# A change to a kernel

A Trainium2 kernel in Tile. Each change is traced through the code before it is run; then its result is given, and at the end why.

## The inputs

From the reference program:

~~~python
D_MODEL = 1024
BATCH = 1
SEQ = 256
DEPTH = 2
DEC_BATCH = 1
DEC_SEQ = 1024
PAST_LEN = 256
GRID_W = 64
N_EVEN = (DEPTH + 1) // 2
N_ODD = DEPTH // 2
A_WIDTH = D_MODEL // 2
A_HEADS = 4
A_HEAD_DIM = A_WIDTH // A_HEADS
A_HALF = A_HEAD_DIM // 2
B_WIDTH = D_MODEL - A_WIDTH
B_HEAD = 64
B_HEADS = B_WIDTH // B_HEAD
LORA_W = 64
LORA_A = 64
LORA_G = 128
IN_B = 3 * B_WIDTH + 2 * LORA_W + 2 * LORA_A + LORA_G
IN_EVEN = 3 * A_WIDTH + IN_B
C_GROUPS = 8
C_GROUP_DIM = D_MODEL // C_GROUPS
D_FF = 2816
ROPE_BASE = 10000.0
Q_BLOCK = 128
RMS_EPS = 1e-6
LNX_EPS = 64e-5
kernel_name = "hybrid_diffattn_rwkv7_fnet_prefix_step"
_drawn_inputs = setup_inputs
def setup_inputs(seed: int = 0) -> dict:
    key = jax.random.key(seed)
    ks = jax.random.split(key, 32)
    D = D_MODEL
    def nrm(k, shape, s):
        return jax.random.normal(k, shape, jnp.float32) * s
    return {
        "x_prompt": nrm(ks[0], (BATCH, SEQ, D), 1.0),
        "x_sample": nrm(ks[1], (DEC_BATCH, DEC_SEQ, D), 1.0),
        "cache_k": nrm(ks[2], (DEC_BATCH, N_EVEN, PAST_LEN, A_HEADS, A_HEAD_DIM), 1.0),
        "cache_v": nrm(ks[3], (DEC_BATCH, N_EVEN, PAST_LEN, A_HEADS, A_HEAD_DIM), 1.0),
        "state_wkv": nrm(ks[4], (DEC_BATCH, N_EVEN, 2, B_HEADS, B_HEAD, B_HEAD), 0.5),
        "c": nrm(ks[5], (DEC_BATCH, D), 1.0),
        "c_ctx": nrm(ks[6], (D,), 1.0),
        "w_ada": nrm(ks[7], (DEPTH, D, 6 * D), 0.5 * D ** -0.5),
        "b_ada": nrm(ks[8], (DEPTH, 6 * D), 0.02),
        "norm_gains": 1.0 + nrm(ks[9], (DEPTH, 4, D), 0.05),
        "w_in_even": nrm(ks[10], (N_EVEN, D, IN_EVEN), D ** -0.5),
        "w_out_even": nrm(ks[11], (N_EVEN, D, D), D ** -0.5),
        "diff_lambda": nrm(ks[12], (N_EVEN, 4, A_HALF), 0.1),
        "diff_subln": 1.0 + nrm(ks[13], (N_EVEN, A_HEAD_DIM), 0.05),
        "rwkv_shift_mu": jax.random.uniform(ks[14], (N_EVEN, 2, IN_B), jnp.float32, 0.0, 0.5),
        "rwkv_w0": jax.random.uniform(ks[15], (N_EVEN, 2, B_WIDTH), jnp.float32, -6.0, -1.0),
        "rwkv_w2": nrm(ks[16], (N_EVEN, 2, LORA_W, B_WIDTH), 0.1),
        "rwkv_a0": nrm(ks[17], (N_EVEN, 2, B_WIDTH), 0.1),
        "rwkv_a2": nrm(ks[18], (N_EVEN, 2, LORA_A, B_WIDTH), 0.1),
        "rwkv_g2": nrm(ks[19], (N_EVEN, LORA_G, B_WIDTH), LORA_G ** -0.5),
        "rwkv_kvec": jnp.array([0.85, 1.0, 0.0], jnp.float32)[None, :, None]
        + nrm(ks[20], (N_EVEN, 3, B_WIDTH), 0.1),
        "rwkv_lnx": jnp.array([1.0, 0.0], jnp.float32)[None, :, None]
        + nrm(ks[21], (N_EVEN, 2, B_WIDTH), 0.05),
        "w_out_odd": nrm(ks[22], (N_ODD, D, D), D ** -0.5),
        "w_ffn_in": nrm(ks[23], (DEPTH, D, 2 * D_FF), D ** -0.5),
        "ffn_conv": nrm(ks[24], (DEPTH, 3, D_FF), 3 ** -0.5),
        "ffn_conv_b": nrm(ks[25], (DEPTH, D_FF), 0.02),
        "w_ffn_out": nrm(ks[26], (DEPTH, D_FF, D), D_FF ** -0.5),
    }
def setup_inputs(seed=0):
    import zlib
    import numpy as np
    out = dict(_drawn_inputs(seed))
    spreads = {}
    factors = {'state_wkv': 172.436,
     'diff_lambda': 4.247,
     'diff_subln': 47.337,
     'ffn_conv_b': 7.766,
     'cache_k': 2.971,
     'rwkv_g2': 3.425,
     'rwkv_lnx': 4.596}
    for name, (base, spread) in spreads.items():
        noise = np.random.default_rng([zlib.crc32(name.encode()), seed]).standard_normal(out[name].shape)
        drawn = base * np.exp(spread * noise) if base else spread * noise
        out[name] = __import__('jax').numpy.asarray(drawn.astype(out[name].dtype))
    for name, factor in factors.items():
        out[name] = (out[name] * factor).astype(out[name].dtype)
    return out
~~~

## The kernel

This version passes the check below. Parts that the changes do not touch are left out, as marked.

~~~python
import math
from contextlib import ExitStack
import numpy as np
import concourse.bass as bass
import concourse.tile as tile
from concourse import mybir
from concourse._compat import with_exitstack
F32 = mybir.dt.float32
F32R = mybir.dt.float32r
AF = mybir.ActivationFunctionType
ALU = mybir.AluOpType
AX = mybir.AxisListType
PSUM = bass.MemoryType.PSUM
D = 1024
LS, LP = 1024, 256
T = LS + LP
# ... lines 17 to 24 left out
C = 64
QB = 6
NC_S, NC_P = LS // C, LP // C
# ... lines 28 to 30 left out
def host_tables():
# ... lines 32 to 51 left out
    inv = (f32(10000.0) ** (-np.arange(16, dtype=f32) / f32(16))).astype(f32)
    row = np.repeat(np.arange(rows, dtype=f32), 64)
    col = np.tile(np.arange(64, dtype=f32), rows)
    ang = np.concatenate([row[:, None] * inv, col[:, None] * inv], axis=-1).astype(f32)
# ... lines 56 to 58 left out
    t["rcos"] = cos[:, fr].T
    t["rsin"] = sin[:, fr].T * np.where(ch % 2 == 0, -1.0, 1.0)[:, None]
# ... lines 61 to 86 left out
def hybrid_step(ctx: ExitStack, tc: tile.TileContext, i: dict, o: dict):
    nc = tc.nc
    def pool(stack, name, bufs=1, space=None, side=None):
        kw = {"space": space} if space is not None else {}
        if side is not None:
# ... lines 92 to 94 left out
    x_d = [tc.dram_tile([T, D], F32, name=f"x_d{j}") for j in range(3)]
    wor_d = tc.dram_tile([8, 63, D], F32, name="wor_d")
    fb_d = tc.dram_tile([15, 128, T], F32, name="fb_d")
    q_d = tc.dram_tile([NH, 128, T], F32, name="q_d")
    k_d = tc.dram_tile([NH, 128, T], F32, name="k_d")
    v_d = tc.dram_tile([T, 512], F32, name="v_d")
    yab_d = tc.dram_tile([D, T], F32, name="yab_d")
# ... lines 102 to 110 left out
    def rsqrt(out, ss, scale, eps, pl, n, rows=128):
# ... lines 112 to 115 left out
        half = eps_c[:rows, 0:1].to_broadcast([rows, n]) if n > 1 else eps_c[:rows, 0:1]
# ... lines 117 to 146 left out
    def ada_steps(l, j, wp, pp, tag, nb, kn, wb, sb):
# ... lines 148 to 171 left out
        bc = lambda t: t.unsqueeze(1).to_broadcast([128, 2, 4])
# ... lines 173 to 177 left out
        if gi is not None:
# ... lines 179 to 198 left out
    def hparts(pl, n):
        return [[pl.tile([128, n], F32R, name=f"h{q}{k}_{n}") for q in "hl"] for k in range(KD)]
    def hpairs(sample, prompt):
        return [tuple(zip(*st)) for st in zip(sample, prompt)]
    def x_rows(src, t0, n):
        if src is None:
            return i["x_sample"][0, t0:t0 + n] if t0 < LS else i["x_prompt"][0, t0 - LS:t0 - LS + n]
        return src[t0:t0 + n]
    def norm_h(pl, tags, pp, tag, nb, src, chunks, hh, A, B):
        tx, tj, tt = tags
        nx = 0
        for t0, n in chunks:
# ... lines 211 to 224 left out
            for k in range(KD):
# ... lines 226 to 229 left out
                nc.scalar.activation(
                    hi, ps[:, :n], AF.Identity, bias=B[:, cnd, k:k + 1], scale=A[:, cnd, k:k + 1]
                )
                t = pl.tile([128, 512], F32, tag=tt[0], bufs=tt[1], name="nt")
                nc.vector.tensor_scalar(
                    out=t[:, :n], in0=ps[:, :n], scalar1=A[:, cnd, k:k + 1], scalar2=B[:, cnd, k:k + 1],
# ... lines 236 to 245 left out
    def norm_tile(pl, tt, pp, tag, nb, xs, t0, hh, A, B):
        cnd = 0 if t0 < LS else 1
        for k0 in range(0, KD, 4):
# ... lines 249 to 252 left out
            for e in range(4):
                k = k0 + e
                hi, lo = hcols(hh[k], 0, t0, 128), hcols(hh[k], 1, t0, 128)
                nc.scalar.activation(
                    hi, ps[:, e, :], AF.Identity, bias=B[:, cnd, k:k + 1], scale=A[:, cnd, k:k + 1]
                )
                nc.vector.tensor_scalar(
                    out=t[:, e, :], in0=ps[:, e, :], scalar1=A[:, cnd, k:k + 1], scalar2=B[:, cnd, k:k + 1],
# ... lines 261 to 282 left out
    with ExitStack() as st:
# ... lines 284 to 293 left out
        with ExitStack() as st2:
# ... lines 295 to 297 left out
            for _ in ada_blocks([(0, j) for j in (2, 3, 0, 1)], xp, pp, "t", 3, 2, 6, 2):
                pass
            A = mod_cols(0, 1)
            B = mod_cols(0, 0)
            norm_h(xp, ([("nx", 6)], ("njk", 1), ("nt", 2)), pp, "t", 3, None, CH, hh, A, B)
# ... lines 303 to 320 left out
        with ExitStack() as st2:
            wp = pool(st2, "wp")
            pp = pool(st2, "pp", space=PSUM)
            for cb in range(4):
# ... lines 325 to 334 left out
                if cb % 2 == 1:
                    for ti in range(T // 128):
# ... lines 337 to 352 left out
        with ExitStack() as st2:
# ... lines 354 to 362 left out
            def do_qk(h, dst, col):
                pss = proj_cm(pp, col + h * 128)
                x = wp.tile([128, T], F32, tag="qx", bufs=2, name="qx")
# ... lines 366 to 377 left out
                if dst is k_d:
# ... lines 379 to 386 left out
            def do_fb(ti):
                pss = proj_cm(pp, 1536 + ti * 128)
                fp = wp.tile([128, T + 4], F32, tag="fpad", bufs=2, name="fpad")
                nc.gpsimd.memset(fp[:, 0:1], 0.0)
                nc.gpsimd.memset(fp[:, LS + 1:LS + 3], 0.0)
                nc.gpsimd.memset(fp[:, T + 3:T + 4], 0.0)
# ... lines 393 to 395 left out
                f = wp.tile([128, T + 2], F32, tag="fsh", bufs=2, name="fsh")
                nc.vector.tensor_scalar(
                    out=f, in0=fp[:, 1:T + 3], scalar1=mc[:, ti:ti + 1], scalar2=None, op0=ALU.mult
                )
                nc.vector.scalar_tensor_tensor(
                    out=f, in0=fp[:, 0:T + 2], scalar=mu[:, 0, ti:ti + 1], in1=f, op0=ALU.mult, op1=ALU.add
                )
                nc.vector.scalar_tensor_tensor(
                    out=f, in0=fp[:, 2:T + 4], scalar=mu[:, 1, ti:ti + 1], in1=f, op0=ALU.mult, op1=ALU.add
# ... lines 405 to 410 left out
                nc.gpsimd.dma_start(out=fb_d[ti, :, LS:T], in_=f[:, LS + 2:T + 2])
# ... lines 412 to 428 left out
            def attn_tiles(h, ks, vt, nk, q0, nq):
                nch = [(n0, min(512, nk - n0)) for n0 in range(0, nk, 512)]
                nj = len(nch)
                for t0 in range(q0, q0 + nq, 128):
# ... lines 433 to 460 left out
                    b3 = lambda t: t.unsqueeze(2).to_broadcast([128, 2, nj])
# ... lines 462 to 482 left out
                    for kb in range(nk // 128):
                        nc.tensor.matmul(
                            pv, lhsT=wt[:, kb, :], rhs=vt[:, kb, :], start=(kb == 0), stop=(kb == nk // 128 - 1)
# ... lines 486 to 508 left out
            def attn_head(h):
                hs = slice(h * 128, (h + 1) * 128)
                ks = [at.tile([128, 1280], F32R, tag=f"ks{m}", name="ks") for m in range(2)]
                vt = at.tile([128, 10, 128], F32, tag="vt", name="av")
                key_stack(ks, h, 0, LS, 256)
                nc.sync.dma_start(
                    out=vt[:, 0:2, :], in_=i["cache_v"][0, 0, :, h, :].rearrange("(a p) d -> p a d", p=128)
                )
                nc.sync.dma_start(out=vt[:, 2:10, :], in_=v_d[0:LS, hs].rearrange("(a p) d -> p a d", p=128))
# ... lines 518 to 526 left out
                yield from attn_tiles(h, ks, vt, 1280, 0, LS)
                ks = [at.tile([128, 1280], F32R, tag=f"ks{m}", name="ksp") for m in range(2)]
                vt = at.tile([128, 10, 128], F32, tag="vt", name="avp")
                key_stack(ks, h, LS, LP, 0)
                nc.sync.dma_start(out=vt[:, 0:2, :], in_=v_d[LS:T, hs].rearrange("(a p) d -> p a d", p=128))
                yield from attn_tiles(h, ks, vt, 256, LS, LP)
# ... lines 533 to 539 left out
            for n, f in enumerate(todo):
                if n >= n0:
                    for _ in range((n + 1 - n0) * 40 // (len(todo) - n0) - (n - n0) * 40 // (len(todo) - n0)):
                        next(tiles)
                f()
            for _ in tiles:
                pass
    with ExitStack() as st:
        rc = pool(st, "rc")
        rw = pool(st, "rw")
        pp = pool(st, "pp2", space=PSUM)
        mk = [rc.tile([128, 128], F32, name=f"mk{d}") for d in range(2)]
        bones = rc.tile([128, 2], F32, name="bones")
        for t_, src in (
            (mk[0], i["mf"]), (mk[1], i["mb"]), (bones, i["bones"]),
        ):
            nc.gpsimd.dma_start(out=t_, in_=src)
        kv = rc.tile([128, 3, 4], F32, name="kv")
        wa0 = rc.tile([128, 2, 2, 4], F32, name="wa0")
        for j in range(3):
            nc.gpsimd.dma_start(out=kv[:, j, :], in_=i["rwkv_kvec"][0, j].rearrange("(k p) -> p k", p=128))
        for d in range(2):
            nc.gpsimd.dma_start(out=wa0[:, 0, d, :], in_=i["rwkv_w0"][0, d].rearrange("(k p) -> p k", p=128))
            nc.gpsimd.dma_start(out=wa0[:, 1, d, :], in_=i["rwkv_a0"][0, d].rearrange("(k p) -> p k", p=128))
        nc.vector.tensor_scalar(out=wa0, in0=wa0, scalar1=0.5, scalar2=None, op0=ALU.mult)
        kv1h = rc.tile([128, 2, 4], F32, name="kv1h")
        nc.vector.tensor_scalar(out=kv1h[:, 0, :], in0=kv[:, 1, :], scalar1=0.5, scalar2=None, op0=ALU.mult)
        nc.vector.tensor_scalar(
            out=kv1h[:, 1, :], in0=kv[:, 1, :], scalar1=-0.5, scalar2=1.0, op0=ALU.mult, op1=ALU.add
        )
        bonk = rc.tile([128, 4, 2], F32, name="bonk")
        for p in range(4):
            nc.vector.tensor_scalar(out=bonk[:, p, :], in0=bones, scalar1=kv[:, 2, p:p + 1], scalar2=None, op0=ALU.mult)
        cmask = rc.tile([128, 256], F32, name="cmask")
        nc.gpsimd.memset(cmask, 1.0)
        nc.gpsimd.memset(cmask.rearrange("p (c s) -> p c s", s=C)[:, :, 0:1], 0.0)
        sbd = [[rc.tile([128, 128], F32, name=f"sbd{d}{j}") for j in range(4)] for d in range(2)]
        for d in range(2):
            for j in range(4):
                nc.gpsimd.memset(sbd[d][j], 0.0)
        bds = [rc.tile([128, 4, 2, 128], F32, name=f"bd{j}") for j in range(2)]
        tzs = [[rc.tile([128, 4, 2, 64], F32, name=f"tz{d}{j}") for j in range(2)] for d in range(2)]
        for t_ in bds + tzs[0] + tzs[1]:
            nc.gpsimd.memset(t_, 0.0)
        nw = [0, 0, [0, 0]]
        ada = ada_blocks(
# ... lines 586 to 596 stand in the diff
        jobs.append([(p, LS) for p in range(4)])
        c3 = lambda t: t.rearrange("p (c s) -> p c s", s=C)
        fl = lambda t: t.rearrange("p a b -> p (a b)")
        def head_sums(src, wt, out, acc):
            ps = pp.tile([128, NTP, 2], F32, tag="g", bufs=2, name="hs_ps")
            for j in range(NTP):
                nc.tensor.matmul(ps[:, j, :], lhsT=src[:, j * 128:(j + 1) * 128], rhs=wt, start=True, stop=True)
            if acc is None:
                nc.vector.tensor_copy(out, ps)
            else:
                nc.vector.tensor_tensor(out=out, in0=ps, in1=acc, op=ALU.add)
        def flips(n, src):
            ps = pp.tile([128, 4, 128], F32, tag="g", bufs=2, name="fl_ps")
            for j in range(n):
                nc.tensor.transpose(ps[:, j, :], src(j), ident)
            return ps[:, 0:n, :]
        def lora(p, d, src, w, which, out):
            ps = pp.tile([128, NP], F32, tag="lo", bufs=LOB, name="lora_ps")
            nc.tensor.matmul(ps, lhsT=w[HS[d], which, :], rhs=src[HS[d], which, :], start=True, stop=True)
            nc.scalar.activation(out, ps, AF.Tanh, bias=wa0[:, which, d, p:p + 1], scale=0.5)
        def piece_prep(J, j):
            p, t0 = J["pcs"][j]
            j0 = NTP * j
            if J.get("wp") != p:
                J["wp"] = p
                J["w"] = rw.tile([128, 2, 128], F32, tag="w2", bufs=2, name="w2")
                for e, nm in enumerate(("rwkv_w2", "rwkv_a2")):
                    for d in range(2):
                        nc.sync.dma_start(out=J["w"][HS[d], e, :], in_=i[nm][0, d, :, p * 128:(p + 1) * 128])
            r = rw.tile([128, NP], F32, tag="r", bufs=4, name="r")
            k = rw.tile([128, NP], F32, tag="k", bufs=4, name="k")
            v = rw.tile([128, NP], F32, tag="tmp", bufs=2, name="v")
            nc.sync.dma_start(out=k, in_=fb_d[4 + p, :, t0:t0 + NP])
            nc.sync.dma_start(out=v, in_=fb_d[8 + p, :, t0:t0 + NP])
            nc.sync.dma_start(out=r, in_=fb_d[p, :, t0:t0 + NP])
            sq = rw.tile([128, NP], F32, tag="tmp", bufs=2, name="sq")
            nc.scalar.activation(sq, k, AF.Square, scale=kv[:, 0, p:p + 1])
            ss = rw.tile([128, NTP, 2], F32, tag="kk_ss", name="kk_ss")
            head_sums(sq, bones, ss, None)
            nc.scalar.copy(J["vt"][:, j0:j0 + NTP, :], flips(NTP, lambda e: v[:, e * 128:(e + 1) * 128]))
            rs = rw.tile([128, NTP, 2], F32, tag="kk_rs", name="kk_rs")
            rsqrt(fl(rs), fl(ss), 1.0, 1e-12, rw, 2 * NTP)
            rsx = rw.tile([128, NTP, 2, 64], F32, tag="tmp", bufs=2, name="rsx")
            nc.vector.tensor_scalar(
                out=rsx, in0=rs.unsqueeze(3).to_broadcast([128, NTP, 2, 64]), scalar1=0.5, scalar2=None, op0=ALU.mult
            )
            kkh = rw.tile([128, NP], F32, tag="kkh", bufs=4, name="kkh")
            nc.vector.scalar_tensor_tensor(
                out=kkh, in0=k, scalar=kv[:, 0, p:p + 1], in1=fl(flips(NTP, lambda e: fl(rsx[:, e]))),
# ... lines 646 to 648 left out
        def unit_values(J, d, j):
# ... lines 650 to 655 left out
            kr = U["kr"] = rw.tile([128, NCP, 2, C], F32, tag=f"kr{d}", bufs=QB, name="kr")
# ... lines 657 to 662 left out
            e1 = rw.tile([128, NCP, C + 1], F32, tag="e1", bufs=2, name="e1")
# ... lines 664 to 667 left out
            if d == 0:
                nc.gpsimd.memset(e1[:, :, 0:1], 1.0)
                nc.scalar.activation(e1[:, :, 1:C + 1], sc, AF.Exp, scale=-0.5 * KAPPA)
                nc.scalar.activation(c3(e2), sc, AF.Exp, scale=0.5 * KAPPA)
                ea, er, wc = e1[:, :, 0:C], e1[:, :, 1:C + 1], C
            else:
                nc.vector.tensor_scalar(
                    out=e1[:, :, 0:1], in0=sc[:, :, C - 1:C], scalar1=-1.0, scalar2=None, op0=ALU.mult
                )
                nc.vector.tensor_tensor(
                    out=e1[:, :, 1:C + 1], in0=sc, in1=sc[:, :, C - 1:C].to_broadcast([128, NCP, C]),
                    op=ALU.subtract,
                )
                nc.scalar.activation(c3(e2), e1[:, :, 0:C], AF.Exp, scale=-0.5 * KAPPA)
                nc.scalar.activation(e1, e1, AF.Exp, scale=0.5 * KAPPA)
                ea, er, wc = e1[:, :, 1:C + 1], e1[:, :, 0:C], 0
            nc.vector.tensor_copy(wcol, e1[:, :, wc:wc + 1])
            bk = rw.tile([128, NCP, 2, C], F32, tag="bkk", bufs=2, name="bk")
# ... lines 686 to 700 left out
            nc.gpsimd.tensor_tensor(
                out=bkw, in0=bk.rearrange("p c a s -> p c (a s)"), in1=wcol.to_broadcast([128, NCP, 128]), op=ALU.mult
# ... lines 703 to 709 left out
        def unit_products(J, d, j):
# ... lines 711 to 713 left out
            msk = mk[d].unsqueeze(1).to_broadcast([128, 4, 128])
            pss = [pp.tile([128, NCP, 128], F32, tag="g", bufs=2, name="G_ps") for _ in range(2)]
# ... lines 716 to 727 left out
            bon = J["bon"][:, NTP * j:NTP * (j + 1)]
            head_sums(ta, bonk[:, J["pcs"][j][0], :], bon, bon if j in J["seen"] else None)
# ... lines 730 to 733 left out
        def job_new(jn):
            J = dict(pcs=jobs[jn], P=jn == 4, u=[[None] * 4, [None] * 4], sh={}, seen=set())
            J["l"] = rw.tile([128, 32, 32], F32, tag="ix", name="il")
            J["vt"] = rw.tile([128, NT, 128], F32, tag="vt", bufs=2, name="vt")
            J["bon"] = rw.tile([128, NT, 2], F32, tag="bon", bufs=2, name="bon")
            if not J["P"]:
                J["si"] = rw.tile([64, 2, 2, 64], F32, tag="si", bufs=1, name="si")
                for d in range(2):
                    nc.sync.dma_start(
                        out=J["si"][:, d], in_=i["state_wkv"][0, 0, d, 2 * jn:2 * jn + 2].rearrange("h i j -> i h j")
                    )
            return J
        def job_prep(J):
            units = [(d, 3 - j if d and not J["P"] else j) for j in range(4) for d in range(2)]
            for n, (d, je) in enumerate(units):
                if n == 4:
                    unit_products(J, *units[3])
                    yield
                if je not in J["sh"]:
                    piece_prep(J, je)
                unit_values(J, d, je)
                yield
                if n not in (0, 4):
                    unit_products(J, *units[n - 1])
                    yield
            unit_products(J, *units[-1])
            yield
        def inverses(J):
            nn = rw.tile([128, 32, 32], F32, tag="nn", name="nn")
            nc.vector.transpose(nn[0:64].rearrange("p s t -> p t s"), J["l"][0:64])
            nc.vector.transpose(nn[64:128], J["l"][64:128])
            x = rw.tile([128, 32, 32], F32, tag="ix", name="x")
            xf = x.rearrange("p s t -> p (s t)")
            nc.gpsimd.memset(xf, 0.0)
            nc.gpsimd.memset(xf[:, 0:1024:33], 1.0)
            for kk in range(31):
                nt, ns = 31 - kk, kk + 1
                tm = rw.tile([128, 256], F32, tag="tm", name="tm")
                tmv = tm[:, 0:ns * nt].rearrange("p (s t) -> p s t", t=nt)
                nc.vector.tensor_tensor(
                    out=tmv, in0=nn[:, kk:kk + 1, kk + 1:32].to_broadcast([128, ns, nt]),
                    in1=x[:, 0:ns, kk:kk + 1].to_broadcast([128, ns, nt]), op=ALU.mult,
                )
                nc.vector.tensor_tensor(out=x[:, 0:ns, kk + 1:32], in0=x[:, 0:ns, kk + 1:32], in1=tmv, op=ALU.add)
                if kk % 4 == 3:
                    yield
            xn = rw.tile([128, 32, 32], F32, tag="nn", name="xn")
            xt = rw.tile([128, 32, 32], F32, tag="t2", name="xt")
            nc.vector.transpose(xt, x)
            nc.vector.transpose(xn, x.rearrange("p s t -> p t s"))
            nc.scalar.copy(xn[0:32], xt[64:96])
            yield
            savt = rw.tile([128, NT, 2, 128], F32, tag="sav", bufs=1, name="sav")
            nc.vector.tensor_copy(savt[64:128, :, 0, :], J["vt"][0:64])
            nc.scalar.copy(savt[64:128, :, 1, :], J["vt"][64:128])
            J["sav"] = savt.rearrange("p a b s -> p (a b) s")
            J["x"] = xn, xt
            yield
        def transforms(J):
            sav = J["sav"]
            xn, xt = J["x"]
            for j in range(4):
                for d in range(2):
                    je = 3 - j if d and not J["P"] else j
                    f0, s0 = 32 * d, 32 * (1 - d)
                    fr, sr = slice(f0, f0 + 32), slice(s0, s0 + 32)
                    src, tn = ((xt, xn), (xn, xn))[d]
                    g, gv = J["u"][d][je]["g"], J["u"][d][je]["gv"]
                    nw[2][d] = 1 - nw[2][d]
                    tz = tzs[d][nw[2][d]]
                    tv = tz.rearrange("p c h s -> p (c h) s")
                    n0, nn_ = 2 * NCP * je, 2 * NCP
                    for b in range(2):
                        bs, ls = slice(32 * b, 32 * b + 32), slice(64 * d + 32 * b, 64 * d + 32 * b + 32)
                        nc.scalar.copy(tv[bs, :, bs], src[ls, :, n0:n0 + nn_].rearrange("s t n -> s n t"))
                    ps = pp.tile([64, 2 * NCP, 32], F32, tag="g", bufs=2, name="mq_ps")
                    qs = rw.tile([64, 2 * NCP, 32], F32, tag="ob", bufs=2, name="mqs")
                    for n in range(nn_):
                        nc.tensor.matmul(ps[sr, n, :], lhsT=gv[fr, n, sr], rhs=tv[fr, n, fr], start=True, stop=True)
                    nc.scalar.copy(qs[sr], ps[sr])
                    ps = pp.tile([64, 2 * NCP, 32], F32, tag="g", bufs=2, name="ms_ps")
                    for n in range(nn_):
                        nc.tensor.matmul(ps[sr, n, :], lhsT=tn[sr, :, n0 + n], rhs=qs[sr, n, :], start=True, stop=True)
                    nc.scalar.copy(tv[sr, :, fr], ps[sr])
                    pv = pp.tile([64, NCP, 2, 64], F32, tag="g", bufs=2, name="gv_ps")
                    for c in range(NCP):
                        for h in range(2):
                            nc.tensor.matmul(
                                pv[:, c, h, :], lhsT=g[64:128, c, h, 0:64], rhs=sav[64:128, NCP * je + c, HS[h]],
                                start=True, stop=True,
                            )
                    for c in range(0, NCP, 2):
                        ps = pp.tile([64, 2, 2, 128], F32, tag="g", bufs=2, name="tb_ps")
                        for e in range(2):
                            for h in range(2):
                                nc.tensor.matmul(
                                    ps[:, e, h, :], lhsT=tz[:, c + e, h, :], rhs=g[:, c + e, h, 64:192],
                                    start=True, stop=True,
                                )
                        nc.scalar.copy(g[0:64, c:c + 2, :, 64:192], ps)
# ... lines 834 to 846 stand in the diff
                    [(4 * e + (j if d == 0 else 3 - j), e, j == 0, False)
                     for q in range(0, 4, 2) for j in range(4) for e in (q, q + 1)] for d in range(2)
                ]
            else:
                steps = [[(j if d == 0 else NCJ - 1 - j, 0, False, j == NCJ - 1) for j in range(NCJ)]
                         for d in range(2)]
            S, nxt = [{}, {}], [0, 0]
            unit = lambda d, c: (J["u"][d][c // NCP], c % NCP)
            def state(d):
                nxt[d] = (nxt[d] + 1) % 4
                return sbd[d][nxt[d]]
            if not J["P"]:
                for d in range(2):
                    ps = pp.tile([128, 64], F32, tag="g", bufs=2, name="si_ps")
                    nc.tensor.transpose(ps, J["si"][:, d].rearrange("i h j -> i (h j)"), ident[0:64, 0:64])
                    S[d][0] = state(d)
                    for h in HS:
# ... lines 864 to 869 stand in the diff
                    U, cl = unit(d, c)
                    if e % 2:
                        chs[d] = pp.tile([128, 192], F32, tag="g", bufs=2, name="ch")
                    else:
                        chs[d] = pp.tile([128, 192], F32, tag=f"ch{d}", name="ch")
                    if not zero:
                        nc.tensor.matmul(chs[d][0:64, 0:128], lhsT=U["kr"][:, cl, 0, :], rhs=S[d][e], start=True, stop=True)
                for d in range(2):
                    c, e, zero, last = steps[d][j]
                    U, cl = unit(d, c)
                    gu = U["g"][0:64, cl, :, 0:64]
                    su = sav[0:64, c, :].rearrange("p (h s) -> p h s", s=64)
                    if zero:
                        nc.vector.tensor_scalar(out=su, in0=gu, scalar1=-1.0, scalar2=None, op0=ALU.mult)
                    else:
                        nc.vector.scalar_tensor_tensor(
                            out=su, in0=chs[d][0:64, 0:128].rearrange("p (h s) -> p h s", s=64), scalar=-1.0, in1=gu,
                            op0=ALU.mult, op1=ALU.subtract,
                        )
                for d in range(2):
                    c, e, zero, last = steps[d][j]
                    U, cl = unit(d, c)
                    if last:
                        continue
                    for h in range(2):
                        nc.tensor.matmul(
                            chs[d][HS[h], 128:192], lhsT=U["g"][:, cl, h, 128:192], rhs=sav[:, c, HS[h]],
                            start=True, stop=True,
                        )
                for d in range(2):
                    c, e, zero, last = steps[d][j]
                    U, cl = unit(d, c)
                    old[d] = S[d].get(e)
                    if last:
                        continue
                    S[d][e] = state(d)
                    for h in HS:
                        if zero:
                            nc.vector.tensor_copy(S[d][e][h, h], chs[d][h, 128:192])
                        else:
                            nc.vector.scalar_tensor_tensor(
                                out=S[d][e][h, h], in0=old[d][h, h], scalar=U["wcol"][h, cl], in1=chs[d][h, 128:192],
                                op0=ALU.mult, op1=ALU.add,
                            )
                for d in range(2):
                    c, e, zero, last = steps[d][j]
# ... lines 916 to 919 left out
                    if not zero:
                        nc.tensor.matmul(y, lhsT=U["kr"][:, cl, 1, :], rhs=old[d], start=True, stop=False)
# ... lines 922 to 926 left out
                    if j % 8 == 7:
                        c0 = 4 * (c // 8)
                        yo = J["y"][:, c0:c0 + 4, :]
                        if (j < 8 or J["P"]) and not (J["P"] and d):
# ... lines 931 to 933 left out
                    if J["P"] and j % 8 >= 6:
# ... lines 935 to 943 left out
        def job_post(J):
            y = J["y"]
            yv = y.rearrange("p a (h s) -> p (a h) s", s=64)
            mean = rw.tile([128, 2 * NT], F32, tag="ln_m", name="ln_m")
            var = rw.tile([128, 2 * NT], F32, tag="ln_v", name="ln_v")
            rs = rw.tile([128, 2 * NT], F32, tag="ln_r", name="ln_r")
            bc = lambda t: t.unsqueeze(2).to_broadcast([128, 2 * NT, 64])
            nc.vector.reduce_sum(mean, yv, axis=AX.X)
            nc.vector.tensor_scalar(out=mean, in0=mean, scalar1=1.0 / 64, scalar2=None, op0=ALU.mult)
            nc.vector.tensor_tensor(out=yv, in0=yv, in1=bc(mean), op=ALU.subtract)
            for a in range(0, 2 * NT, NT):
                sq = pp.tile([128, NT, 64], F32, tag="g", bufs=2, name="sq_ps")
                nc.scalar.activation(sq, yv[:, a:a + NT], AF.Square)
                nc.vector.reduce_sum(var[:, a:a + NT], sq, axis=AX.X)
            rsqrt(rs, var, 1.0 / 64, LNX_EPS, rw, 2 * NT)
            nc.vector.tensor_tensor(out=yv, in0=yv, in1=bc(rs), op=ALU.mult)
            pl = None
            for j, (p, t0) in enumerate(J["pcs"]):
                if p != pl:
                    pl = p
                    lnx = rw.tile([128, 2, 128], F32, tag="lnx", name="lnx")
                    g2 = rw.tile([128, 128], F32, tag="g2", name="g2")
                    nc.sync.dma_start(out=g2, in_=i["rwkv_g2"][0, :, p * 128:(p + 1) * 128])
                    for a in range(2):
                        nc.sync.dma_start(
                            out=lnx[:, a, :], in_=i["rwkv_lnx"][0, a, p * 128:(p + 1) * 128].partition_broadcast(128)
                        )
                j0 = NTP * j
                lv = lambda a: lnx[:, a, :].unsqueeze(1).to_broadcast([128, NTP, 128])
                ys, ts = y[:, j0:j0 + NTP, :], J["vb"][:, j0:j0 + NTP, :]
                nc.vector.tensor_tensor(out=ys, in0=ys, in1=lv(0), op=ALU.mult)
                nc.gpsimd.tensor_tensor(out=ts, in0=ts, in1=lv(1), op=ALU.add)
                nc.vector.tensor_tensor(out=ys, in0=ys, in1=ts, op=ALU.add)
                sg = rw.tile([128, NP], F32, tag="sg", bufs=1, name="sg")
                nc.sync.dma_start(out=sg, in_=fb_d[14, :, t0:t0 + NP])
                gp = pp.tile([128, NP], F32, tag="g", bufs=2, name="gg_ps")
                nc.tensor.matmul(gp, lhsT=g2, rhs=sg, start=True, stop=True)
                ob = rw.tile([128, NP], F32, tag="ob", bufs=2, name="ob")
                nc.scalar.copy(ob, gp)
                nc.vector.tensor_tensor(out=ob, in0=fl(flips(NTP, lambda e: y[:, j0 + e, :])), in1=ob, op=ALU.mult)
                nc.sync.dma_start(out=yab_d[512 + p * 128:512 + (p + 1) * 128, t0:t0 + NP], in_=ob)
                yield
        def run(*gens):
            todo = [[g, n, 0] for g, n in gens if n]
            while todo:
                t = min(todo, key=lambda t: (t[2] + 1) / t[1])
                t[2] += 1
                if next(t[0], 0) == 0 or t[2] == t[1]:
                    todo.remove(t)
        def steps(order, **gens):
            for c in order.replace(" ", ""):
# ... lines 995 to 1023 stand in the diff
        nc.gpsimd.dma_start(out=dst_rows(t0, 128), in_=f)
    st_a.close()
    st_w, st_h = ExitStack(), ExitStack()
    fw = pool(st_w, "fw1", side="right")
    hp = pool(st_h, "fh")
    hh = hpairs(hparts(hp, LS), hparts(hp, LP))
    mlp_in = hh, mod_cols(0, 4), mod_cols(0, 3)
    with ExitStack() as st:
        xp = pool(st, "ox")
        wp = pool(st, "ow", side="right")
        pp = pool(st, "op", space=PSUM)
        whl = []
        for k in range(KD):
            raw = xp.tile([128, D], F32, tag="of", bufs=2, name="o_raw")
            nc.sync.dma_start(out=raw, in_=i["w_out_even"][0, k * 128:(k + 1) * 128, :])
            hi = wp.tile([128, D], F32R, name=f"o_hi{k}")
            lo = wp.tile([128, D], F32R, name=f"o_lo{k}")
            split(raw, hi, lo)
            whl.append((hi, lo))
        gg = load_gates(xp, 0, 2)
        todo = []
        for t0 in range(0, T, 128):
            yh = fw.tile([128, KD, 128], F32R, tag="f_hi", bufs=2, name="oyh")
            yl = fw.tile([128, KD, 128], F32R, tag="f_lo", bufs=2, name="oyl")
            for k in range(0, KD, 4):
                y = fw.tile([128, 4, 128], F32, tag="f_raw", bufs=3, name="oy")
                nc.sync.dma_start(out=y, in_=yab_d.rearrange("(k p) t -> p k t", p=128)[:, k:k + 4, t0:t0 + 128])
                split(y, yh[:, k:k + 4], yl[:, k:k + 4])
            f = xp.tile([128, D], F32, tag="of", bufs=2, name="of")
            for hf in range(2):
                cs = slice(hf * 512, hf * 512 + 512)
                ps = pp.tile([128, 512], F32, tag="o", bufs=4, name="o_ps")
                for k in range(KD):
                    mm3(ps, (yh[:, k, :], yl[:, k, :]), (whl[k][0][:, cs], whl[k][1][:, cs]), k == 0, k == KD - 1)
                nc.scalar.copy(f[:, cs], ps)
            if todo:
                norm_tile(xp, ("nt", 2), pp, "n", 4, *todo.pop(), *mlp_in)
            finish_tile(xp, f, gg, None, lambda a, n: x_d[0][a:a + n], t0)
            if t0 < LS:
                xs = xp.tile([128, D], F32, tag="nxs", bufs=2, name="nxs")
                norm_scale(xp, ("njk", 1), f, xs)
                todo.append((xs, t0))
    def ffn(l, src, dst_rows, st, fw, hh, A, B, first, late, order, then):
        with st:
# ... lines 1068 to 1092 left out
            def mid(f, ws, chunks, steps=None):
                gp = wp.tile([128, T + 4], F32, tag="gp", name="gp")
                nc.gpsimd.memset(gp[:, 0:1], 0.0)
                nc.gpsimd.memset(gp[:, LS + 1:LS + 3], 0.0)
                nc.gpsimd.memset(gp[:, T + 3:T + 4], 0.0)
                ups = []
                for j, (t0, n) in enumerate(chunks):
                    if steps and j == 2:
                        wu = wload(f * 128)
                        for c in chunks[:2]:
                            ups.append(up(wu, *c))
                            next(steps)
                    o0 = t0 + 1 if t0 < LS else t0 + 3
                    nc.scalar.copy(gp[:, o0:o0 + n], up(ws, t0, n))
                    if steps and j < 2:
                        next(steps)
                cv = wp.tile([128, T + 2], F32, tag="cv", name="cv")
                nc.vector.tensor_scalar(
                    out=cv, in0=gp[:, 1:T + 3], scalar1=cw[:, 1, f:f + 1], scalar2=None, op0=ALU.mult
                )
                for j in (0, 2):
                    nc.vector.scalar_tensor_tensor(
                        out=cv, in0=gp[:, j:T + 2 + j], scalar=cw[:, j, f:f + 1], in1=cv, op0=ALU.mult, op1=ALU.add
                    )
                nc.scalar.activation(cv, cv, AF.Silu, bias=cw[:, 3, f:f + 1])
                if not steps:
                    wu = wload(f * 128)
                mh = wp.tile([128, T], F32R, tag="mh", bufs=3, name="mh")
                ml = wp.tile([128, T], F32R, tag="ml", bufs=3, name="ml")
                for j, (t0, n) in enumerate(chunks):
                    o0 = t0 if t0 < LS else t0 + 2
                    md = wp.tile([128, 512], F32, tag="md", bufs=2, name="md")[:, :n]
                    ps = ups[j] if j < len(ups) else up(wu, t0, n, "b" if steps else "a")
# ... lines 1126 to 1147 left out
            def down(f, mids, first):
                for hf in range(2):
                    ws = [down_w(f + e, hf, ("d_hi", "d_lo"), 3) for e in range(2)]
                    for j in range(T // 128):
# ... lines 1152 to 1169 left out
            def norms():
# ... lines 1171 to 1177 left out
                for x, t0 in last:
                    norm_tile(wp, ("md", 2), pp, "b", 4, x, t0, hh, A, B)
# ... lines 1180 to 1182 left out
            acc = [hp.tile([128, D], F32, name=f"acc{j}") for j in range(T // 128)]
# ... lines 1184 to 1205 left out
    F = {}
    def modulated(pl, cnd, nm):
        t = pl.tile([128, KD, 128], F32, name=f"{nm}{cnd}")
        nc.gpsimd.tensor_tensor(
            out=t, in0=F[nm].unsqueeze(1).to_broadcast([128, KD, 128]),
            in1=F["A"][:, cnd, :].unsqueeze(2).to_broadcast([128, KD, 128]), op=ALU.mult,
        )
        return t
    def fourier_tables():
# ... lines 1215 to 1218 left out
        F["A"] = mod_cols(1, 1)
# ... lines 1220 to 1253 left out
    with ExitStack() as st:
# ... lines 1255 to 1258 left out
        A, B = F["A"], F["B"]
# ... lines 1260 to 1267 left out
        def fold(cnd, n):
# ... lines 1269 to 1281 left out
            jn = n if cnd == 0 else 4
            for gq in (0, 4):
# ... lines 1284 to 1303 left out
                for w in range(2):
                    v = [
                        t[:, gq // 2:gq // 2 + 2, :].rearrange("p a (e c) -> p (a e) c", e=2) for t in F["ab"][jn][w]
# ... lines 1307 to 1311 left out
                a64 = [t[:, gq:gq + 4] for t in F["a64"][jn]]
# ... lines 1313 to 1332 left out
        nc.vector.tensor_tensor(out=z0[:, :, 0:2], in0=ps, in1=A.rearrange("p c k -> p k c"), op=ALU.mult)
# ... lines 1334 to 1452 left out
        for cnd in range(2):
            for n, _ in enumerate(sums(cnd)):
# ... lines 1455 to 1466 left out
        A, B = mod_cols(1, 4), mod_cols(1, 3)
# ... lines 1468 to 1482 left out
        E = {
# ... lines 1484 to 1488 left out
        def rms(xp, f, rows=128):
            ss = xp.tile([128, 1], F32, tag="nss", bufs=4, name="nss")
            nc.scalar.activation(E["j"]()[:rows], f, AF.Square, accum_out=ss[:rows])
# ... lines 1492 to 1500 left out
        def outputs(cnd, lt, g, xp, flip):
# ... lines 1502 to 1518 left out
            def norm(m):
                if cnd == 0:
                    norm_tile(xp, ("nt", 2), *E["n"], xs[m], t0s[m], hh, A, B)
# ... lines 1522 to 1535 left out
            for ps, cs in zip(E["f"](), (slice(0, 512), slice(512, 1024))):
# ... lines 1537 to 1548 left out
        def output0(xp):
# ... lines 1550 to 1568 left out
            nc.vector.tensor_tensor(out=z1, in0=ps[:, :, 0], in1=A[:, 0, :], op=ALU.mult)
# ... lines 1570 to 1591 left out
    def last_ones(wp, pp, norms):
        E["j"] = lambda: wp.tile([128, T + 2], F32, tag="cv", name="jk")[:, 0:D]
        E["f"] = lambda: [pp.tile([128, 512], F32, tag="b", bufs=4, name="f_ps") for _ in range(2)]
        E["n"] = pp, "b", 4
# ... lines 1596 to 1610 left out
    ffn(
        1, x2, y_rows, st_w, pool(st_w, "fw1", side="right"), hh, A, B,
        [(0, 384), (640, 384), (384, 256), (1024, 256)], last_ones, range(T // 128), lambda: None,
# ... lines 1614 to 1625 left out
def kernel(**inputs):
# ... lines 1627 to 1643 left out
    return tuple(r.results[0][f"out_{name}"] for name, _ in _OUTS)
~~~

## The check

Each version is built for the chip and then run in the instruction-level simulator with its race detector on. The run must end, and the outputs must be finite and agree with the reference within bounds. A version can fail by a data race, a semaphore race, a deadlock, NaN or inf, wrong values, a read of memory that it has not written, or a refusal by the build. The simulator fills memory that was never written with NaN and refuses most reads of bytes that still belong to an earlier tile. Tile gives a tile its slot at its first write; tiles of one tag take their slots in the order in which the code first writes them, while other ready work may be reordered; a deadlock over slots is found when the kernel is built.

## Change 1, to the kernel above

~~~diff
--- before.py
+++ after.py
@@ -586,11 +586,10 @@
             [(0, j) for j in range(4, 12)] + [(1, j) for j in range(12)], rw, pp, "ada", 1, 1, 2, 1
         )
         LOB = 1
-        A0, A1, A2 = 0, 20, 6
-        XP = "TTTT CTCTCTCT CCCCCCCCCCCC"
-        XS = "TTCTCTCC P CTPCTP CC P CTPCTP CC PP"
-        Y1 = "CEA CEAA CEA CEAA EAA EAA EAA EAA EAA"
-        Y2 = "POPOPOPOPPPPP AAAAA"
+        A0, A1 = 0, 20
+        XP = "TTOTTO CTCTCTCTO CCCCCCCCCCCC"
+        XS = "TTP CTCTPO CCPP O CTPCTP CCP O CTPCTP CCPP O PPPPPP"
+        YS = "CEA CEAA CEA CEAA EAA EAA EAA EAA EAA"
         NT, NCJ = 8, 16
         NP, NTP, NCP = 256, 2, 4
         jobs = [[(p, NP * j) for j in range(4)] for p in range(4)]
@@ -834,13 +833,6 @@
                     nc.scalar.copy(g[0:64, :, :, 0:64], pv)
                     yield
         def chains(J):
-            J["y"] = rw.tile([128, NT, 128], F32, tag="y", name="y")
-            J["vb"] = rw.tile([128, NT, 128], F32, tag="vb", bufs=1, name="vb")
-            nc.gpsimd.tensor_tensor(
-                out=J["vb"].rearrange("p a (h s) -> p (a h) s", s=64),
-                in0=J["vt"].rearrange("p a (h s) -> p (a h) s", s=64),
-                in1=fl(J["bon"]).unsqueeze(2).to_broadcast([128, 2 * NT, 64]), op=ALU.mult,
-            )
             sav = J["sav"]
             if J["P"]:
                 steps = [
@@ -864,6 +856,15 @@
                         nc.scalar.copy(S[d][0][h, h], ps[h])
             yps = [None, None]
             for j in range(NCJ):
+                if j == 7:
+                    J["y"] = rw.tile([128, NT, 128], F32, tag="y", name="y")
+                if j == 8:
+                    J["vb"] = rw.tile([128, NT, 128], F32, tag="vb", bufs=1, name="vb")
+                    nc.gpsimd.tensor_tensor(
+                        out=J["vb"].rearrange("p a (h s) -> p (a h) s", s=64),
+                        in0=J["vt"].rearrange("p a (h s) -> p (a h) s", s=64),
+                        in1=fl(J["bon"]).unsqueeze(2).to_broadcast([128, 2 * NT, 64]), op=ALU.mult,
+                    )
                 chs, old = [None, None], [None, None]
                 for d in range(2):
                     c, e, zero, last = steps[d][j]
@@ -995,29 +996,20 @@
                 next(gens[c], 0)
         J = job_new(0)
         run((job_prep(J), 16), (ada, A0))
-        inv = inverses(J)
-        nxt = job_new(1)
-        prep = job_prep(nxt)
-        run((inv, 9), (ada, A1), (prep, 4))
-        run((prep, 4), (ada, A2))
+        run((inverses(J), 9), (ada, A1))
+        post = iter(())
         for jn in range(5):
-            chain, post = chains(J), job_post(J)
-            tr = transforms(J)
-            if nxt is None:
-                steps(XP, T=tr, C=chain, A=ada)
-                run((chain, 99))
-                run((post, 99))
-                for _ in ada:
-                    pass
-                break
-            steps(XS, T=tr, C=chain, P=prep, A=ada)
-            inv = inverses(nxt)
-            old = [chain, post]
-            steps(Y1, C=chain, E=inv, A=ada)
+            chain, tr = chains(J), transforms(J)
+            nxt = job_new(jn + 1) if jn < 4 else None
+            prep = job_prep(nxt) if nxt else iter(())
+            steps(XS if nxt else XP, T=tr, C=chain, P=prep, A=ada, O=post)
+            post = job_post(J)
+            if nxt:
+                steps(YS, C=chain, E=inverses(nxt), A=ada)
             J = nxt
-            nxt = job_new(jn + 2) if jn < 3 else None
-            prep = job_prep(nxt) if nxt else iter(())
-            steps(Y2, O=post, E=inv, A=ada, P=prep)
+        for _ in ada:
+            pass
+        run((post, 99))
     def finish_tile(xp, f, gg, src, dst_rows, t0):
         x = post_norm(xp, f, gg[0 if t0 < LS else 1], x_rows(src, t0, 128), None)
         nc.vector.tensor_tensor(out=f, in0=f, in1=x, op=ALU.add)
~~~

### Trace

1. The diff, in order.
   - Constants: A2 is dropped, XP and XS are rewritten, and Y1 and Y2 become YS. These strings drive the generators T, C, P, O, E and A.
   - `chains`: the allocation of `J["y"]` (tag y) moves to j == 7. The allocation and GpSimd write of `J["vb"]` (tag vb, bufs=1) move to j == 8.
   - Driver: the first `inverses` runs without a prep beside it. The next job is created inside the loop. `post` of one job is stepped as O during the next job, and `ada` and the last `post` are drained at the end.

2. Generator lengths.
   - `transforms` yields 4 × 2 = 8.
   - `job_prep` yields 8 after the values. It yields 6 more for n in 1, 2, 3, 5, 6, 7, one at n == 4 and one at the end, which makes 16.
   - `inverses` yields at kk = 3, 7, 11, 15, 19, 23, 27, then two more, which makes 9.
   - `job_post` has its `yield` inside `for j, (p, t0) in enumerate(J["pcs"])`, and every job has four pieces, so it needs 4 calls. The first call also runs the normalisation.
   - The yield of `chains` is in left-out lines. The old strings called it 12 + 4 = 16 times for NCJ = 16, so one per j is consistent.

3. XS, `TTP CTCTPO CCPP O CTPCTP CCP O CTPCTP CCPP O PPPPPP`.
   - T: 2 + 2 + 2 + 2 = 8.
   - C: 2 + 2 + 2 + 2 + 2 + 2 = 12.
   - P: 1 + 1 + 2 + 2 + 1 + 2 + 2 + 6 = 17, one above 16, and `next(gens[c], 0)` absorbs the surplus.
   - O: 4.
   - YS gives C 4 and E 9, so C reaches 16. Prep, transforms and inverses of jobs 0 to 3 are complete. So are the posts of jobs 0, 1 and 2, which run during jobs 1, 2 and 3.

4. Does `inverses(nxt)` overwrite what the current job still reads? Its `xn`, `xt` (tags nn, t2) are read by `transforms(J)`, whose eight T calls all stand in XS before the first E. Its `savt` (bufs=1) is written at the last two E calls, after the sixteenth C. `J["l"]` and `x` share tag ix, and the new `l` is first written by P calls after the current job's `x` was consumed. Closed by the order of the strings and by Tile's slot waits.

5. Does creating `nxt` before the chain starts disturb `si` (bufs=1)? The load of the next `si` is written in code before the current chain transposes its own. The new first write must wait for the old release, and the transposes do not depend on it. The new load is a Sync DMA, and ready loads may be placed ahead of it. The passing kernel also called `job_new(1)` before the first `chains` step, so the form is buildable there. No fault follows from it.

6. Can tag y deadlock? In XS the eighth C runs j = 7, where `yo = J["y"][:, c0:c0 + 4, :]` is taken; the copy itself is in left-out lines. Only O1 and O2 stand before it, so O3 and O4 still read the old y in `flips` and `ys`. With one slot the new first write waits for the old release, that is, for O4.
   - Does O4 in turn need something behind the new y? It takes `sg`, `ob` and PSUM tag g, and reads `g2` and `lnx`, which O1 loaded.
   - Tag g users written between j = 7 and O4 are transforms, prep and O3. Chains use g only for odd e, and e is 0 for non-P jobs.
   - Prep before O4 reaches P11, values for three units per direction. `kr` has 6 slots, so 4 + 3 needs the first unit of the current job. Its readers are chunks 0 to 3, before the j = 7 copy.
   - No cycle is visible in the printed lines. The yps tag is in left-out lines.

7. vb at j == 8 behaves alike. C9 writes it on GpSimd and O3, O4 still use the old vb in place. The slot wait holds the new write until O4, while the O4 instructions are ready and may be placed earlier. Its inputs `vt` and `bon` have bufs=2, and by C9 all units of this job have filled them. `job_post` reads vb only after the chain has ended. No fault shown.

8. XP, used when jn == 4: `TTOTTO CTCTCTCTO CCCCCCCCCCCC`.
   - T: 2 + 2 + 4 = 8.
   - C: 4 + 12 = 16.
   - O: one in TTO, one in the second TTO, one closing CTCTCTCTO, so 3.
   - Here `post` is `job_post` of job 3, needing 4 calls. Call 1 does normalisation and piece 0, call 2 piece 1, call 3 piece 2. Does something supply call 4?

9. Right after `steps(XS if nxt else XP, ...)` comes `post = job_post(J)`, now with J the prompt job. The old generator is dropped while suspended after piece 2. The closing `run((post, 99))` drains only the prompt's post. Nothing emits piece j = 3 of job 3.

10. What that piece writes: p = 3, t0 = 256 × 3 = 768, so `yab_d[512 + p * 128:512 + (p + 1) * 128, t0:t0 + NP]` is rows 896 to 1023, columns 768 to 1023. Could another write cover it? The other posts write p = 0 to 2 at sample columns, or any p at column LS = 1024 and beyond. In the printed lines rows from 512 up are written only by `job_post`. Rows 0 to 511 belong by layout to attention, whose store is in left-out lines.

11. Who reads it? The output projection loads `yab_d.rearrange("(k p) t -> p k t", p=128)[:, k:k + 4, t0:t0 + 128]` for every t0 up to T. At t0 = 768 and k = 4 the slice contains k index 7, rows 896 to 1023. That DMA reads DRAM never written, and t0 = 896 repeats it. The bytes hold the simulator's NaN fill. What that DMA loads feeds `split` and `mm3` and so x_d rows 768 to 1023.

12. Ada after the loop: remaining blocks are drained before `rw` closes, so modulation columns are complete. Dropping A2 only moves where blocks are emitted. Closed.

13. Weighing. The slot waits on y and vb are the possible build trouble, but no cycle shows in the printed lines. The missing fourth O in XP holds on every schedule. A 128 × 256 block of `yab_d` is never produced and is read by the output projection. The forecast is a read of never-written memory, with NaN downstream as the other face of the same fault.

Verdict before the run: it reads memory that it has not written, or goes out of bounds (chance of passing: 4 in 100).

### Result

The version produced NaN or inf.

~~~text
NonfiniteError: yab_d_67 has 16384 nan elements, 25%
~~~

## Trying a fix

Step 9 found it. `yab_d_67` is one 128 × 4 × 128 load, 65536 elements; its 16384 nan, 25%, are one 128 × 128 k block, half of the missing piece. `XP` must supply the fourth `O`; before the eighth `C` it precedes the prompt's `J["y"]`.

~~~diff
--- before.py
+++ after.py
@@ -588,5 +588,5 @@
         LOB = 1
         A0, A1 = 0, 20
-        XP = "TTOTTO CTCTCTCTO CCCCCCCCCCCC"
+        XP = "TTOTTO CTCTCTCTOO CCCCCCCCCCCC"
         XS = "TTP CTCTPO CCPP O CTPCTP CCP O CTPCTP CCPP O PPPPPP"
         YS = "CEA CEAA CEA CEAA EAA EAA EAA EAA EAA"
~~~

Job 3's post now gets four calls before `post` is rebound, so piece 3 writes rows 896 to 1023 at columns 768 to 1023. The added piece stands after C4, beside the third, and adds no tile size. Its last reads of y and vb precede the prompt's new tiles. The remaining risks are a cycle over tag g with left-out chain lines, or wrong values that the NaN hid; both look small. Chance of passing: 93 in 100.

The patched version passed the check.

The run confirms that a fourth `O` in `XP` removes the NaN and that the tag g users of the added piece build and run; the patched version was not run on a chip. It cures the fault, since job 3's last piece is now emitted, and keeps the whole change. Draining `post` before `post = job_post(J)` would also emit the piece without a letter count, but it was not run. In the prompt's turn it would write the piece after the chain's new tiles of the one-slot tags y and vb and after the chain's tag g tiles, so whether it builds without a deadlock over slots rests on left-out chain lines.

## Why change 1 failed

A suspended generator emits nothing more once its only name is rebound, and neither Tile nor a semaphore can supply a write that was never emitted. The rule follows from `post = job_post(J)` and the letters of `XP`. The kernel before the change was protected by four O in `Y2` for every job but the last, and by `run((post, 99))` for that one. By the code a chip is harmed too: the projection would use whatever DRAM holds (not run).

The trace in hindsight. The forecast was right about the cause; the check reports it as NaN inside the bytes read from `yab_d`. Steps 8 and 9 decided it, by three O against four pieces and the dropped generator.

False: step 4, `savt` "written at the last two E calls"; both writes follow the eighth yield, so the ninth call alone makes them. Step 6, "Chains use g only for odd e"; `si_ps` also takes tag g, at the first C. Step 6, "chunks 0 to 3"; for d = 1 they are 15 to 12, still steps 0 to 3. Step 7, "O3, O4 still use the old vb" at C9; in `CCP O CTPCTP` O3 stands before the ninth C, so only O4 is written after it.

The patched version keeps `XS` and passed, so the slot doubts of steps 5, 6 and 7 bring no deadlock in that order. The yield of `chains` in step 2, the y copies and yps tag in step 6, and the attention store in step 10 rested on left-out lines.

To carry over. When a change re-interleaves generators by order strings, count each letter against that generator's yields, summed over the strings that step it, for every job, the last included, and check that a generator is exhausted before its variable is rebound.
